# A change to a kernel

A Trainium2 kernel in raw Bass. Each change is traced through the code before it is run; then its result is given, and at the end why.

## The inputs

From the reference program:

~~~python
D_MODEL = 1024
BATCH = 1
SEQ = 512
DEPTH = 1
DEC_BATCH = 8
DEC_SEQ = 1
PAST_LEN = 1024
PAGE_SIZE = 128
MIX_WIDTH = D_MODEL
CONV_CH = MIX_WIDTH // 2
CONV_K = 31
HEAD_DIM = 64
N_HEADS = (MIX_WIDTH - CONV_CH) // HEAD_DIM
N_KV = 2
GQA_R = N_HEADS // N_KV
ROT_DIM = HEAD_DIM // 4
ROPE_THETA = 500000.0
CMP_LEN = 32
CMP_STRIDE = 16
CMP_HIDDEN = 2 * HEAD_DIM
SEL_BLOCK = 64
N_SEL = 16
WINDOW = 512
Q_BLOCK = 64
D_FF = 4 * D_MODEL
N_IN = 2 * CONV_CH + N_HEADS * HEAD_DIM + 6 * N_KV * HEAD_DIM + 3 * N_HEADS
EPS = 1e-6
NEG = -1e30
kernel_name = 'hymba_conformer_nsa_decode_step'
~~~

The reference program's inputs, by name, type and shape:

~~~text
x_prompt: float32 [1, 512, 1024]
x_sample: float32 [8, 1, 1024]
cache_k_cmp: float32 [1, 80, 128, 2, 64]
cache_v_cmp: float32 [1, 80, 128, 2, 64]
cache_k_sel: float32 [1, 80, 128, 2, 64]
cache_v_sel: float32 [1, 80, 128, 2, 64]
cache_k_win: float32 [1, 8, 512, 2, 64]
cache_v_win: float32 [1, 8, 512, 2, 64]
cache_conv: float32 [1, 8, 30, 512]
page_table: int32 [8, 8]
g_pre_mix: float32 [1, 1024]
w_in: float32 [1, 1024, 2328]
conv_w: float32 [1, 31, 512]
conv_b: float32 [1, 512]
conv_ln_g: float32 [1, 512]
conv_ln_b: float32 [1, 512]
cmp_k_w1: float32 [1, 32, 64, 128]
cmp_k_b1: float32 [1, 128]
cmp_k_w2: float32 [1, 128, 64]
cmp_k_pe: float32 [1, 32, 64]
cmp_v_w1: float32 [1, 32, 64, 128]
cmp_v_b1: float32 [1, 128]
cmp_v_w2: float32 [1, 128, 64]
cmp_v_pe: float32 [1, 32, 64]
w_out: float32 [1, 1024, 1024]
g_post_mix: float32 [1, 1024]
g_pre_ffn: float32 [1, 1024]
w_up: float32 [1, 1024, 4096]
w_down: float32 [1, 4096, 1024]
g_post_ffn: float32 [1, 1024]
~~~

## The kernel

This version passes the check below. Parts that the changes do not touch are left out, as marked.

~~~python
from contextlib import ExitStack
import numpy as np
import concourse.bass as bass
from concourse import mybir
F32 = mybir.dt.float32
F32R = mybir.dt.float32r
BF16 = mybir.dt.bfloat16
I32 = mybir.dt.int32
U32 = mybir.dt.uint32
ALU = mybir.AluOpType
ACT = mybir.ActivationFunctionType
AX = mybir.AxisListType
P = 128
D = 1024
KT = D // P
TP = 512
NS = 8
T = TP + NS
HT = T // 2
QT = TP // P
CH = 512
CT = CH // P
# ... lines 23 to 25 left out
G = 2
# ... lines 27 to 41 left out
V_GPRE, V_CB, V_LG, V_LB, V_GPOST, V_GPRE2, V_GPOST2 = 0, 8, 12, 16, 20, 28, 36
V_B1, V_CW, V_PE = 44, 46, 46 + CT * TAPS
N_VEC = V_PE + 32
# ... lines 45 to 64 left out
DA_CMP, DA_SS, DA_WE, DA_PT, DA_OD, DA_OH = 1, 2, 3, 4, 5, 7
# ... lines 66 to 68 left out
DV_CMAX, DV_PN, DV_DROP, DV_SMAX, DV_WMAX, DV_PS, DV_P = 7, 11, 20, 22, 23, 29, 33
DP_PN, DP_IM1, DP_IM2, DP_PTS, DP_PT, DP_OT = 1, 2, 3, 4, 5, 6
PC_DONE = 10
TV_SUM, TV_XC = 3, 4
TV_NRM = TV_XC + CT + 1
def hymba_step(nc, A):
    ctx = ExitStack()
    with ctx:
        def psum(name):
            return ctx.enter_context(nc.psum_tensor(name, [P, 2, 512], F32))
        def sem(name):
            return ctx.enter_context(nc.semaphore(name))
# ... lines 81 to 100 left out
        vec = sb("vec", [P, N_VEC])
# ... lines 102 to 107 left out
        sq = [sb(f"sq{i}", [P, T]) for i in range(2)]
# ... lines 109 to 120 left out
        oH, oL, od = b["oH"], b["oL"], b["od"]
        rks, rkw = ([b[n][:, i, :] for i in range(2)] for n in ("rks", "rkw"))
        actH = [(cH if k < CT else oH)[:, k % CT, :] for k in range(KT)]
        actL = [(cL if k < CT else oL)[:, k % CT, :] for k in range(KT)]
# ... lines 125 to 138 left out
        inproj = [("sg", [P, T], F32), ("zr0", [P, T], F32), ("zr1", [P, T], F32), ("zr2", [P, T], F32),
                  ("t1", [P, T], F32), ("t2", [P, T], F32), ("kf0", [P, T], F32), ("kf1", [P, T], F32),
                  ("ktok", [P, 4, QT + 1, P], F32), ("gT", [24, T], F32),
                  ("wg", [P, KT * 24], F32), ("wgH", [P, KT * 24], F32R), ("wgL", [P, KT * 24], F32R),
                  ("XP", [P, 2, 8, 68], F32)]
        attn = [("KTb0", [P, 1536], F32), ("KTb1", [P, 1536], F32), ("PT", [P, 864], F32), ("PTn", [8, 128], F32), ("osel", [P, 8], F32),
# ... lines 145 to 150 left out
        probs = [("Pb1", [P, G, 512], F32), ("Pb2", [P, G, 512], F32), ("PTb1", [P, G, 512], F32),
                 ("PcT", [P, 2, TP], F32)]
# ... lines 153 to 172 left out
        (uP, yC, qT, kT, knew, vtok, gtok) = (out[n] for n, _, _ in mixer)
        (sg, zr0, zr1, zr2, t1, t2, kf0, kf1, ktok, gT, wg, wgH, wgL, XP) = (out[n] for n, _, _ in inproj)
        zr, kf = [zr0, zr1, zr2], [kf0, kf1]
        first_w = yC[:, :, :].rearrange("p c t -> p (c t)")
        psq = [zr0, zr1, zr2, t1, t2, kf0, kf1, sg]
        (KTb0, KTb1, PT, PTn, osel, Ss, Sw, Pd, Sc0, pnT, im1, im2, sb0, tj, tg, gB, nw, dsm, Qc, Qpad,
         smc, smx, sms, smr) = (out[n] for n, _, _ in attn)
        Pb1, Pb2, PTb1, PcT = (out[n] for n, _, _ in probs)
        XH = out["XH"]
        KTb = [KTb0, KTb1]
        Pb = [KTb0[:, 0:1024].rearrange("p (g n) -> p g n", g=G), Pb1, Pb2]
        PTb = [KTb1[:, 0:1024].rearrange("p (g n) -> p g n", g=G), PTb1]
# ... lines 185 to 190 left out
        sqb = [sq[0]] + [sq[1] if k % 2 else rb for k in range(1, KT)]
        hH, hL, fs, r2, rl0, rl1, h20, h21 = (out[n] for n, _, _ in ffn)
        rl, h2 = [rl0, rl1], [h20, h21]
        sqb2 = [sq[0]] + [sq[1] if k % 2 else h20 for k in range(1, KT)]
# ... lines 195 to 202 left out
        PA, PB, PR, PS = psum("PA"), psum("PB"), psum("PR"), psum("PS")
# ... lines 204 to 217 left out
        s_ahi = sem("block_hi_by_scalar")
# ... lines 219 to 229 left out
        s_xt, s_xh, s_xl, s_cmm = sem("x_turned"), sem("x_hi"), sem("x_lo"), sem("cmp_unit")
        s_pad, s_nws = sem("x_pads_zeroed"), sem("new_key_scores")
        s_hg, s_pm, s_pme = sem("prompt_gelu_done"), sem("prompt_cmp_out"), sem("prompt_cmp_out_used")
        s_bias, s_gelu, s_w2m, s_w2e = sem("cmp_bias"), sem("gelu_done"), sem("cmp_out"), sem("cmp_out_used")
# ... lines 234 to 237 left out
        s_dA, s_dV, s_dP = sem("dec_act"), sem("dec_dve"), sem("dec_pe")
        s_dpv = sem("dec_pv")
        s_cS, s_cX, s_cP, s_cT, s_cE = (sem(n) for n in ("pc_scores", "pc_exp", "pc_probs", "pc_turned", "pc_evac"))
# ... lines 241 to 247 left out
        s_tv, s_ta, s_tp = sem("tail_dve"), sem("tail_act"), sem("tail_pe")
        s_evt = sem("tile_evacuated")
        s_scaled, s_res = sem("branch_scaled"), sem("residual_added")
        s_r = sem("mlp_scale_step")
        s_fsq, s_acc, s_fg = sem("f_squared"), sem("f_squares_summed"), sem("f_gained")
# ... lines 253 to 258 stand in the diff
        s_lo19 = sem("third_mlp_block_first_half_split")
        s_fsqh, s_fgh = sem("f_half_squared"), sem("f_half_gained")
        block = ctx.enter_context(nc.Block())
# ... lines 262 to 264 left out
        def _(sp):
# ... lines 266 to 272 left out
            sp.dma_start(vec[:, :], A["vecs"]).then_inc(s_vec, 16)
# ... lines 274 to 345 left out
        def _(pool):
# ... lines 347 to 354 left out
            def split(b, s, raw_count, n_split, free_sem=None, free_count=0):
# ... lines 356 to 361 left out
                pool.tensor_tensor(wL[1 - s][:, :], wraw[s][:, :], wH[1 - s][:, :].bitcast(F32), ALU.subtract)\
# ... lines 363 to 377 left out
            for kv in range(2):
                pool.tensor_copy(XP[:, kv, :, 64:66], vec[:, V_PE + 16 * kv:V_PE + 16 * kv + 16]
# ... lines 380 to 386 left out
            pool.tensor_tensor(wgL[:, :], wg[:, :], wgH[:, :].bitcast(F32), ALU.subtract).then_inc(s_wgs, 1)
# ... lines 388 to 416 left out
            gather(6)
            value_load(2)
            value_load(3)
# ... lines 420 to 425 stand in the diff
                pool.tensor_tensor(wL[b % 2][:, :], wraw[b % 2][:, :], wH[b % 2][:, :].bitcast(F32), ALU.subtract)\
                    .then_inc(s_split, 1)
            pool.wait_ge(s_ahi, AHI_18 + 4)
            pool.tensor_tensor(llo, wraw[0][:, 0:BW // 2], w19h[:, 0:BW // 2].bitcast(F32), ALU.subtract)\
                .then_inc(s_lo19, 1)
            pool.tensor_tensor(hlo, wraw[0][:, BW // 2:BW], w19h[:, BW // 2:BW].bitcast(F32), ALU.subtract)\
# ... lines 432 to 437 stand in the diff
                for e in range(2):
                    split(19, e, 16 * (9 + i), 2 * i + e, s_grp, 28 + 4 * i + 2 * e)
            for k in range(1, 6):
# ... lines 441 to 450 left out
        def _(act):
# ... lines 452 to 472 left out
            def block_hi(b):
# ... lines 474 to 478 left out
                act.activation(wH[b % 2][:, :], wraw[b % 2][:, :], ACT.Copy).then_inc(s_ahi, 1)
# ... lines 480 to 488 left out
            for k in range(4, KT):
                act.activation(first_w[:, k * 2 * P:(k + 1) * 2 * P], wraw[0][:, k * 2 * P:(k + 1) * 2 * P], ACT.Copy,
                               scale=vec[:, V_GPRE + k:V_GPRE + k + 1]).then_inc(s_gwa, 1)
            block_hi(B_IN + 1)
            for k in range(KT):
                act.wait_ge(s_nt, k + 1)
                act.activation(actH[k], sq[k % 2][:, :], ACT.Copy).then_inc(s_nh, 1)
            load_table(ACT.Sigmoid)
            def tok_evac(c):
                act.wait_ge(s_tok, c + 1)
                dst = vtok[:, (c - 3) // 2] if c in (3, 5) else ktok[:, TOKSLOT[c]]
                act.activation(dst[:, 0:QT, :], PS[:, 0, :].rearrange("p (t d) -> p t d", t=QT), ACT.Copy)\
                    .then_inc(s_tokA, 1)
            def store_tok(c):
                act.wait_ge(s_tokA, c + 1)
                act.wait_ge(s_tokD, c + 1)
                src = vtok[:, (c - 3) // 2] if c in (3, 5) else ktok[:, TOKSLOT[c]]
                act.dma_start(A["p_rows"][c].rearrange("(t p) d -> p t d", p=P), src[:, 0:QT, :])\
                    .then_inc(s_kcd if c < 2 else s_tokst, 16)
                dst = A["s_rows"][c] if c < 4 else A["s_win"][c - 4][:, WIN - 1, :]
                act.dma_start(dst, src[0:NS, QT, :]).then_inc(s_tokst, 16)
            def key_copies(bi, kfi):
                act.wait_ge(s_rope, kfi + 1)
                act.activation(kT[:, bi, :], kf[kfi % 2][:, 0:TP], ACT.Copy).then_inc(s_kzc, 1)
                act.activation(knew[:, bi, :], kf[kfi % 2][:, TP:T], ACT.Copy).then_inc(s_kzc, 1)
            def prompt_chunks():
# ... lines 515 to 517 left out
                for kv, own in enumerate((kf[0], zr[1])):
                    for jj in range(2):
                        h = slice(jj * HD, (jj + 1) * HD)
                        for g, src in ((jj, own[h, 0:TP]), (1 - jj, PR[h, kv, :])):
                            act.activation(XP[h, kv, :, g * 32:(g + 1) * 32],
                                           src.rearrange("p (c t j) -> p t c j", t=8, j=2)[:, :, :, jj], ACT.Copy)\
# ... lines 524 to 526 left out
            for n in range(N_Z):
# ... lines 528 to 538 left out
                else:
# ... lines 540 to 549 left out
                    act.activation(zr[z % 3][:, :].rearrange("p (a b) -> p a b", a=2), PZ[n % 2][:, :, 0:HT],
                                   ACT.Copy, scale=(HD ** -0.5 if z >= 6 else 1.0)).then_inc(s_z, 1)
# ... lines 552 to 573 left out
            def x_evac(u, i):
# ... lines 575 to 577 left out
                act.activation(XH[:, u % 2, 512 * i:512 * i + 512].rearrange("p (j n) -> p j n", j=2),
                               PR[:, i % 2, :].rearrange("p (j n) -> p j n", j=2), ACT.Copy).then_inc(s_xh, 1)
            def gelu(u):
                kv = u // 4
                act.wait_ge(s_cmm, u + 1)
                if u >= 2:
                    act.wait_ge(s_w2m, u - 1)
                act.activation(hc[u % 2][:, :], PB[:, ACC_BANK[u], 0:256], ACT.Gelu_apprx_tanh,
                               bias=biasc[:, kv:kv + 1]).then_inc(s_gelu, 1)
            def key_evac(b, q):
# ... lines 588 to 590 left out
                act.activation(KTb[b % 2][:, 512 * q:512 * q + 512], PS[:, 0, :], ACT.Copy).then_inc(s_ktA, 1)
            def score_evac(hb, c):
# ... lines 593 to 596 left out
                act.activation(dst, PA[32 * src:32 * src + 32, hb, :], ACT.Copy).then_inc(s_scx, 1)
# ... lines 598 to 613 left out
            for i in range(4):
                x_evac(5, i)
                if i == 1:
                    act.wait_ge(s_dV, DV_CMAX)
                    act.activation(Sc0[:, 0:63], PS[0:64, 1, 160:223], ACT.Exp, bias=dsm[:, 0:1],
                                   accum_out=dsm[:, 1:2]).then_inc(s_dA, 1)
            gelu(4)
            def square_conv(t):
                act.wait_ge(s_tv, TV_XC + t)
                if t >= 2:
                    act.wait_ge(s_tp, t)
                act.activation(sq[t % 2][:, :], yC[:, t, :], ACT.Square).then_inc(s_ta, 1)
# ... lines 626 to 635 left out
            act.activation(rb[:, :].rearrange("p (a b) -> p a b", a=2), PA[:, :, 0:HT], ACT.Sqrt, bias=epsc[:, :])\
                .then_inc(s_ta, 1)
            x_evac(7, 0)
            x_evac(7, 1)
            act.wait_ge(s_dV, DV_SMAX)
            act.activation(Ss[:, 0:PAST + 1], Ss[:, 0:PAST + 1], ACT.Exp, bias=dsm[:, 8:9], accum_out=dsm[:, 9:10])\
                .then_inc(s_dA, 1)
            act.wait_ge(s_dV, DV_WMAX)
            act.activation(Sw[:, 0:WIN + 1], Sw[:, 0:WIN + 1], ACT.Exp, bias=dsm[:, 4:5], accum_out=dsm[:, 5:6])\
                .then_inc(s_dA, 1)
# ... lines 646 to 649 left out
            gelu(6)
            act.wait_ge(s_dP, DP_PTS)
            act.activation(PT[:, 0:512], PR[:, 0, :], ACT.Copy).then_inc(s_dA, 1)
# ... lines 653 to 670 stand in the diff
                if s >= LAG:
                    u = s - LAG
                    r, br, i = PAIRS[u]
# ... lines 674 to 676 left out
                    act.activation(PTb[u % 2][:, :, 0:(i + 1) * P], PR[:, :, 0:(i + 1) * P], ACT.Copy)\
                        .then_inc(s_ev, 1)
                if s < N_PAIRS:
                    r, br, i = PAIRS[s]
                    act.wait_ge(s_mx, s + 1)
                    for g in range(G):
# ... lines 683 to 694 stand in the diff
                if s >= PER_R + LAG + 2 and s % PER_R == LAG + 2 and s < N_PAIRS:
                    rr = s // PER_R - 1
                    act.wait_ge(s_pv, PER_R * (rr + 1))
                    act.activation(actH[CT + rr][:, 0:TP], PS[:, rr % 2, :], ACT.Copy).then_inc(s_oh, 1)
            act.wait_ge(s_pv, N_PAIRS)
            act.activation(actH[KT - 1][:, 0:TP], PS[:, 1, :], ACT.Copy).then_inc(s_oh, 1)
# ... lines 701 to 706 stand in the diff
                square(1, k, PZ[k % 2][:, :, 0:HT])
                if k % 2 == 1:
                    b = 15 + k // 2
                    act.wait_ge(s_raw[b % 2], 16 * (7 if b == 15 else 8))
                    act.activation(wH[b % 2][:, :], wraw[b % 2][:, :], ACT.Copy).then_inc(s_ahi, 1)
            act.wait_ge(s_raw[0], 16 * 9)
            act.activation(w19h, wraw[0][:, :], ACT.Copy).then_inc(s_ahi, 1)
# ... lines 714 to 720 left out
            def hi_half(k, hf):
                c = slice(hf * HT, (hf + 1) * HT)
                act.wait_ge(s_res, KT * hf + k + 1)
                act.activation(actH[k][:, c], xT[:, k, c], ACT.Copy, scale=vec[:, V_GPRE2 + k:V_GPRE2 + k + 1])\
# ... lines 725 to 736 left out
            for fh in range(2):
                act.dma_start(A["s_win"][fh][:, 0:WIN - 1, :], A["win_rows"][fh][:, 1:WIN, :]).then_inc(s_out, 16)
                def hidden(j, c, h_dst):
                    f = 16 * fh + 4 * j + c
                    act.wait_ge(s_evt, 8 + 8 * fh + f + 1)
                    if not isinstance(j, int) or fh or f >= 2:
                        act.wait_ge(s_hl, f - 1)
                    act.activation(h2[c % 2][:, :], rl[c % 2][:, :], ACT.Square).then_inc(s_h2, 1)
                    act.wait_ge(s_h2, f + 1)
                    act.activation(h_dst, h2[c % 2][:, :], ACT.Copy).then_inc(s_hh, 1)
# ... lines 747 to 752 left out
                if fh == 0:
                    act.wait_ge(s_hl, 16)
# ... lines 755 to 757 left out
            act.wait_ge(s_hl, 32)
            fsq = [rl0, h21, h20, h21, h20, h21, sq[0], sq[1]]
            for k in range(KT - 2):
# ... lines 761 to 764 left out
                act.activation(fs[:, k, :], fs[:, k, :], ACT.Copy, scale=vec[:, V_GPOST2 + k:V_GPOST2 + k + 1])\
                    .then_inc(s_fg, 1)
            def f_half(k, hf):
# ... lines 768 to 773 left out
                act.activation(fs[:, k, c], fs[:, k, c], ACT.Copy, scale=vec[:, V_GPOST2 + k:V_GPOST2 + k + 1])\
# ... lines 775 to 783 left out
        def _(dve):
# ... lines 785 to 787 left out
            def add_square(norm, k):
# ... lines 789 to 791 left out
                dve.tensor_tensor(sq[0][:, :], sq[0][:, :], (sqb if norm == 1 else sqb2)[k][:, :], ALU.add)\
# ... lines 793 to 797 left out
            def norm_lo(k):
                dve.wait_ge(s_nh, k + 1)
                dve.tensor_tensor(actL[k], sq[k % 2][:, :], actH[k].bitcast(F32), ALU.subtract).then_inc(s_nl, 1)
            def block_lo(b):
                dve.wait_ge(s_ahi, b - 2)
                dve.tensor_tensor(wL[b % 2][:, :], wraw[b % 2][:, :], wH[b % 2][:, :].bitcast(F32), ALU.subtract)\
# ... lines 804 to 809 left out
            for k in range(4):
                dve.tensor_scalar(first_w[:, k * 2 * P:(k + 1) * 2 * P], wraw[0][:, k * 2 * P:(k + 1) * 2 * P],
                                  vec[:, V_GPRE + k:V_GPRE + k + 1], None, ALU.mult).then_inc(s_gwd, 1)
            rinv(1, 1)
            for k in range(KT):
# ... lines 815 to 818 left out
                dve.scalar_tensor_tensor(out=sq[k % 2][:, :], in0=xT[:, k, :], scalar=vec[:, V_GPRE + k:V_GPRE + k + 1],
# ... lines 820 to 832 left out
            def tap(t, cols):
# ... lines 834 to 836 left out
                if k == 0:
                    first = vec[:, V_CB + t:V_CB + t + 1].broadcast_to([P, cols.stop - cols.start])
# ... lines 839 to 867 left out
            def rope(z):
# ... lines 869 to 875 left out
                dve.tensor_tensor(t2[:, :].rearrange("p (a b) -> p a b", a=2), PR[:, :, 0:HT],
# ... lines 877 to 887 left out
            def tok_evac_s(c):
                dve.wait_ge(s_tok, c + 1)
                dst = vtok[0:NS, (c - 3) // 2] if c in (3, 5) else ktok[0:NS, TOKSLOT[c]]
                dve.tensor_copy(dst[:, QT, :], PS[0:NS, 1, 0:P]).then_inc(s_tokD, 1)
            for n in range(N_Z + 2):
                if n < 8:
                    if n % 2 == 1:
# ... lines 895 to 897 left out
                        if n == 1:
                            dve.tensor_tensor(sg[:, :].rearrange("p (a b) -> p a b", a=2), PR[:, :, 0:HT],
# ... lines 900 to 925 left out
            dve.tensor_copy(gtok[:, 0:QT, :], PS[:, 0, 0:96].rearrange("p (t j) -> p t j", t=QT)).then_inc(s_gtk, 1)
            dve.tensor_copy(gtok[0:NS, QT, :], PS[0:NS, 0, 96:120]).then_inc(s_gtk, 1)
            dve.wait_ge(s_rope, 7)
            for kv in range(2):
                conv_some(3 + kv)
                dve.wait_ge(s_pcm, kv + 1)
                dve.tensor_tensor(biasc[:, kv:kv + 1], PA[:, kv, 64:65], vec[:, V_B1 + kv:V_B1 + kv + 1], ALU.add)\
# ... lines 933 to 937 left out
            def x_lo(u, i):
                dve.wait_ge(s_xh, 4 * u + i + 1)
                dve.tensor_tensor(XL[:, u % 2, 512 * i:512 * i + 512].rearrange("p (j n) -> p j n", j=2),
                                  PR[:, i % 2, :].rearrange("p (j n) -> p j n", j=2),
                                  XH[:, u % 2, 512 * i:512 * i + 512].bitcast(F32).rearrange("p (j n) -> p j n", j=2),
                                  ALU.subtract).then_inc(s_xl, 1)
# ... lines 944 to 947 left out
                dve.tensor_copy(KTb[b % 2][:, 512:1024], PS[:, 1, :]).then_inc(s_ktD, 1)
            def cmp_out_evac(u):
                kv, pr = divmod(u, 4)
# ... lines 951 to 962 stand in the diff
                    h = slice(rr * 64 + g * 32, rr * 64 + (g + 1) * 32)
                    dve.tensor_copy(vcBD[h, rr, g * HD:(g + 1) * HD], PS[h, 1, 0:HD]).then_inc(s_pme, 1)
            dve.memset(Qc[:, :], 0.0).then_inc(s_q, 1)
            dve.memset(Qpad[:, :], 0.0).then_inc(s_q, 1)
            dve.wait_ge(s_q, 2)
            for g in range(G):
                h = slice(g * HD, (g + 1) * HD)
                src = qT[h, :, TP:T]
                dve.tensor_copy(Qc[h, :].rearrange("p (b g r) -> p g r b", b=NS, g=G)[:, g], src).then_inc(s_q, 1)
# ... lines 972 to 974 left out
            def v(ins):
                ins.then_inc(s_dV, 1)
                nv[0] += 1
                dve.wait_ge(s_dV, nv[0])
# ... lines 979 to 983 left out
            p4 = Pc.rearrange("p (i h n) -> p i h n", i=QT, h=NH)
            p3 = Pc.rearrange("p (h n) -> p h n", n=32)
            vis, visb = (C(c, 128).rearrange("p (i n) -> p i n", i=QT).unsqueeze(2).broadcast_to([P, QT, NH, 32])
# ... lines 987 to 991 left out
            x_lo(0, 2)
            x_lo(0, 3)
# ... lines 994 to 996 left out
            for bi, S_, col in ((0, Ss, PAST), (1, Sw, WIN)):
                v(dve.tensor_tensor(nw[:, bi, :], PS[0:64, 1, bi * 8:bi * 8 + 8], C(C_BM, 8, 0, 64), ALU.mult))
                v(dve.tensor_reduce(S_[:, col:col + 1], nw[:, bi, :], AX.X, ALU.add))
            assert nv[0] == DV_CMAX - 1
            def sample_conv():
                for t in range(CT):
                    w = vec[:, V_CW + t * TAPS:V_CW + (t + 1) * TAPS].unsqueeze(1).broadcast_to([P, NS, TAPS])
                    dve.tensor_tensor(ctmp[:, t], uS[:, t, :, :], w, ALU.mult).then_inc(s_ys, 1)
                dve.wait_ge(s_ys, CT)
                dve.tensor_reduce(yC[:, :, TP:T], ctmp[:, :, :, :], AX.X, ALU.add).then_inc(s_ys, 1)
                dve.wait_ge(s_ys, CT + 1)
                dve.tensor_tensor(yC[:, :, TP:T], yC[:, :, TP:T],
                                  vec[:, V_CB:V_CB + CT].unsqueeze(2).broadcast_to([P, CT, NS]), ALU.add)\
                    .then_inc(s_ys, 1)
            tv = [0]
            def tvi(ins, wait=True):
                ins.then_inc(s_tv, 1)
                tv[0] += 1
                if wait:
                    dve.wait_ge(s_tv, tv[0])
            for u in range(4):
                key_evac(2 * u)
                x_lo(u + 1, 0)
                conv_some(2)
                if u >= 1:
                    cmp_out_evac(u - 1)
                x_lo(u + 1, 1)
                if u == 0:
                    cv(dve.tensor_reduce(cmx, p3, AX.X, ALU.max))
                    cv(dve.tensor_tensor(p3, p3, cmx.unsqueeze(2).broadcast_to([P, 32, 32]), ALU.subtract))
                conv_some(2)
                key_evac(2 * u + 1)
                x_lo(u + 1, 2)
                conv_some(2)
                x_lo(u + 1, 3)
# ... lines 1032 to 1038 left out
            tvi(dve.tensor_tensor(ysm[:, :], yC[:, 0, :], yC[:, 1, :], ALU.add))
            tvi(dve.tensor_tensor(ysm[:, :], ysm[:, :], yC[:, 2, :], ALU.add))
            tvi(dve.tensor_tensor(ysm[:, :], ysm[:, :], yC[:, 3, :], ALU.add))
            assert tv[0] == TV_SUM
            dve.memset(PT[:, 832:864], 0.0).then_inc(s_sel, 1)
            dve.tensor_reduce(osel[:, :], ident[:, :].rearrange("p (j n) -> p n j", j=4)[:, 0:8, :], AX.X, ALU.add)\
                .then_inc(s_sel, 1)
            cmp_out_evac(3)
            x_lo(5, 0)
            x_lo(5, 1)
# ... lines 1049 to 1051 left out
            x_lo(5, 2)
            dve.wait_ge(s_dA, DA_CMP)
# ... lines 1054 to 1058 left out
            x_lo(5, 3)
            dve.wait_ge(s_dP, DP_PN)
            v(dve.tensor_copy(pnT[:, :], PS[0:64, 1, 64:128]))
            dve.wait_ge(s_tp, 1)
            for t in range(CT):
                y3 = yC[:, t, :].rearrange("p (a b) -> p a b", a=2)
                tvi(dve.tensor_tensor(y3, y3, PA[:, :, 0:HT], ALU.subtract), wait=False)
                if t == 0:
                    dve.wait_ge(s_dP, DP_IM1)
                    v(dve.tensor_copy(im1[:, :], PS[0:64, 1, 128:144]))
            assert tv[0] == TV_XC - 1 + CT
            x_lo(6, 0)
            cmp_out_evac(4)
            x_lo(6, 1)
            dve.wait_ge(s_dP, DP_IM2)
# ... lines 1074 to 1081 left out
            x_lo(6, 2)
            x_lo(6, 3)
# ... lines 1084 to 1092 left out
            x_lo(7, 0)
            cmp_out_evac(5)
            x_lo(7, 1)
            for a_ in range(2):
                v(dve.tensor_scalar(Pd[:, a_, :], Sc0[:, :], gB[:, 0:1], C(C_PAR + a_, 1, 0, 64), ALU.mult, ALU.mult))
            for bi, S_, n_, o, na in ((0, Ss, PAST, 8, DA_SS), (1, Sw, WIN, 4, DA_WE)):
                dve.wait_ge(s_dA, na)
                v(dve.tensor_scalar_max(dsm[:, o + 2:o + 3], dsm[:, o + 1:o + 2], 1e-30))
                v(dve.reciprocal(dsm[:, o + 3:o + 4], dsm[:, o + 2:o + 3]))
                v(dve.tensor_scalar(S_[:, 0:n_ + 1], S_[:, 0:n_ + 1], dsm[:, o + 3:o + 4], gB[:, 1 + bi:2 + bi],
                                    ALU.mult, ALU.mult))
                v(dve.tensor_scalar(nw[:, bi, :], C(C_BM, 8, 0, 64), S_[:, n_:n_ + 1], None, ALU.mult))
# ... lines 1105 to 1119 stand in the diff
            cv(dve.tensor_scalar_max(csum, csum, 1e-30))
            cv(dve.reciprocal(cinv, csum))
            for g in range(G):
                cinv_g = cinv.rearrange("p (i r g) -> p i r g", i=QT, r=R)[:, :, :, g]
                cv(dve.tensor_tensor(cinv_g, cinv_g, gtok[:, 0:QT, g * R:(g + 1) * R], ALU.mult))
# ... lines 1125 to 1135 stand in the diff
                    dve.wait_ge(s_S, s + 1)
                    dve.tensor_reduce(smx[:, 2 * s:2 * s + 2], PZ[s % 2][:, :, 0:(i + 1) * P], AX.X, ALU.max,
                                      negate=True).then_inc(s_mx, 1)
                if s >= 1:
# ... lines 1140 to 1146 left out
                    dve.wait_ge(s_sm, 2 * u + 2)
                    for g in range(G):
                        gc = 8 * (1 + br) + g * R + r
# ... lines 1150 to 1161 stand in the diff
                if s >= PER_R + LAG + 2 and s % PER_R == LAG + 2 and s < N_PAIRS:
                    rr = s // PER_R - 1
                    dve.wait_ge(s_oh, rr + 1)
                    dve.tensor_tensor(actL[CT + rr][:, 0:TP], PS[:, rr % 2, :], actH[CT + rr][:, 0:TP].bitcast(F32),
                                      ALU.subtract).then_inc(s_ol, 1)
            dve.wait_ge(s_oh, R)
# ... lines 1168 to 1173 stand in the diff
                dve.wait_ge(s_grp, N_Z + k + 1)
                dve.wait_ge(s_sq, k + 1)
                dve.tensor_scalar(mixT[:, k, :].rearrange("p (a b) -> p a b", a=2), PZ[k % 2][:, :, 0:HT],
                                  vec[:, V_GPOST + k:V_GPOST + k + 1], None, ALU.mult).then_inc(s_evt, 1)
                if k >= 1:
                    add_square(1, k)
            def mix_half(k, hf):
                dve.wait_ge(s_sqh, 2 * hf + k - 5)
                dve.tensor_scalar(mixT[:, k, hf * HT:(hf + 1) * HT], PZ[k % 2][:, hf, 0:HT],
                                  vec[:, V_GPOST + k:V_GPOST + k + 1], None, ALU.mult).then_inc(s_evt if hf else s_evh, 1)
            def norm_half(hf):
                c = slice(hf * HT, (hf + 1) * HT)
                dve.wait_ge(s_std, 2 + hf)
                for j in range(KT + 2):
# ... lines 1188 to 1193 left out
                    if k >= 0:
                        dve.wait_ge(s_res, KT * hf + k + 1)
                        dve.wait_ge(s_nh, KT * (1 + hf) + k + 1)
                        dve.scalar_tensor_tensor(out=actL[k][:, c], in0=xT[:, k, c],
                                                 scalar=vec[:, V_GPRE2 + k:V_GPRE2 + k + 1],
                                                 in1=actH[k][:, c].bitcast(F32), op0=ALU.mult, op1=ALU.subtract)\
# ... lines 1200 to 1217 left out
            for fh in range(2):
                def relu(j, c):
                    dve.wait_ge(s_grp, GB + 32 * fh + 4 * j + c + 1)
                    pz = (PA, PB, PR, PS)[c] if fh == 0 and isinstance(j, int) else PZ[c % 2]
                    dve.tensor_scalar(rl[c % 2][:, :].rearrange("p (a b) -> p a b", a=2), pz[:, :, 0:HT],
                                      0.0, None, ALU.max).then_inc(s_evt, 1)
                def hidden_lo(j, c, hi, lo):
                    dve.wait_ge(s_hh, 16 * fh + 4 * j + c + 1)
                    dve.tensor_tensor(lo, h2[c % 2][:, :], hi.bitcast(F32), ALU.subtract).then_inc(s_hl, 1)
# ... lines 1227 to 1272 left out
            def y_inv(hf):
                dve.wait_ge(s_std, 4 + hf)
                dve.reciprocal(PR[:, hf, 0:HT], rb[:, hf * HT:(hf + 1) * HT]).then_inc(s_rinv, 1)
                dve.wait_ge(s_rinv, 4 + hf)
            def y_scale(k, hf):
                c = slice(hf * HT, (hf + 1) * HT)
                dve.tensor_tensor(fs[:, k, c], fs[:, k, c], PR[:, hf, 0:HT], ALU.mult).then_inc(s_ym, 1)
# ... lines 1280 to 1299 left out
        def _(pe):
# ... lines 1301 to 1469 left out
            def turn_keys(b, q):
# ... lines 1471 to 1475 left out
                elif q == 1:
                    if b >= 1:
                        pe.wait_ge(s_ktD, b)
                    else:
                        pe.wait_ge(s_dV, DV_CMAX - 1)
# ... lines 1481 to 1497 left out
            def cmp_out(u):
# ... lines 1499 to 1502 left out
                if u == 4:
                    pe.wait_ge(s_dV, DV_PN + 2)
                if u == 5:
                    pe.wait_ge(s_dV, DV_PN + 3)
# ... lines 1507 to 1515 left out
                mm.then_inc(s_w2m, 1)
# ... lines 1517 to 1522 left out
            def mean_conv():
                pe.wait_ge(s_tv, TV_SUM)
# ... lines 1525 to 1528 left out
            def square_means(t):
                pe.wait_ge(s_tv, TV_XC - 1 + CT)
                pe.wait_ge(s_ta, t + 1)
# ... lines 1532 to 1535 left out
            def turn_probs():
                pe.wait_ge(s_dV, DV_PS)
# ... lines 1538 to 1540 left out
                mm.then_inc(s_dP, 1)
                pe.wait_ge(s_dV, DV_P)
                for r in range(4):
                    pe.transpose(PR[:, 1, r * 64:(r + 1) * 64], Sw[:, r * P:(r + 1) * P], ident[0:64, 0:64])
                pe.transpose(PR[:, 1, 256:320], Pd[:, :, :].rearrange("p a n -> p (a n)"), ident[0:64, 0:64])
                for bi in range(2):
                    mm = pe.transpose(PS[0:8, 0, bi * 64:(bi + 1) * 64], nw[:, bi, :], ident[0:64, 0:64])
                mm.then_inc(s_dP, 1)
            def between(u, jp):
# ... lines 1550 to 1564 left out
                if (u, jp) == (4, 7):
                    pe.wait_ge(s_dV, DV_PN)
                    pe.transpose(PS[0:64, 1, 64:128], Sc0[:, :], ident[0:64, 0:64]).then_inc(s_dP, 1)
                if (u, jp) == (5, 0):
                    pe.wait_ge(s_dV, DV_PN + 1)
                    pe.matmul(PS[0:64, 1, 128:144], pnT[:, :], C(C_OV, 16, 0, 64), start=True, stop=True)\
                        .then_inc(s_dP, 1)
                if (u, jp) == (5, 3):
                    pe.wait_ge(s_dV, DV_PN + 2)
                    pe.wait_ge(s_w2e, 5)
                    pe.matmul(PS[0:64, 1, 144:160], C(C_RS, 64, 0, 64), im1[:, :], start=True, stop=True)\
                        .then_inc(s_dP, 1)
# ... lines 1577 to 1613 left out
            for g in range(G):
# ... lines 1615 to 1624 left out
            for i in range(QT):
# ... lines 1626 to 1634 left out
            for bi in range(2):
                pe.matmul(PS[0:64, 1, bi * 8:bi * 8 + 8], Qc[:, :], knew[:, bi, :], start=True, stop=True)
            pe.matmul(PS[0:64, 1, 16:40], C(C_EB, 64, 0, 8), gtok[0:8, QT, :], start=True, stop=True)\
# ... lines 1638 to 1640 left out
            pe.wait_ge(s_dA, DA_PT)
            pe.wait_ge(s_dV, DV_P + 2)
            pe.wait_ge(s_sel, 2)
            for b in range(NS):
# ... lines 1645 to 1654 left out
                for n, (c0, rows) in enumerate(chunks):
                    q = 32 * (n % 4)
                    mm = pe.matmul(PS[q:q + 32, b // 4, (b % 4) * P:(b % 4 + 1) * P],
# ... lines 1658 to 1664 stand in the diff
                            c = (i % 2) * 256 + rp * P
                            mm = pe.transpose(PR[:, i // 2, c:c + P], Pc[:, i * 256 + rp * P:i * 256 + (rp + 1) * P],
                                              ident[:, :])
                    mm.then_inc(s_cT, 1)
            pe.wait_ge(s_ta, CT + 1)
            pe.wait_ge(s_initd, 2)
            for s in range(N_PAIRS + LAG + 1):
                u, w = s - LAG, s - LAG - 1
                if s < N_PAIRS:
                    r, br, i = PAIRS[s]
                    if s >= 2:
                        pe.wait_ge(s_ex, 2 * (s - 1))
# ... lines 1677 to 1694 stand in the diff
                    if u >= 1:
                        pe.wait_ge(s_ev, u)
                    for g in range(G):
                        for j in range(i + 1):
                            mm = pe.transpose(PR[:, g, j * P:(j + 1) * P], Pb[u % 3][:, g, j * P:(j + 1) * P], ident[:, :])
# ... lines 1700 to 1705 stand in the diff
                              skip_group_check=True)
                if s < N_PAIRS:
                    r, br, i = PAIRS[s]
                    for g in range(G):
# ... lines 1710 to 1713 left out
                if w >= 0:
                    r, br, i = PAIRS[w]
                    pe.wait_ge(s_ev, w + 1)
                    for j in range(i + 1):
                        for g in range(G):
                            mm = pe.matmul(PS[g * HD:(g + 1) * HD, r % 2, i * P:(i + 1) * P],
# ... lines 1720 to 1726 stand in the diff
                b = B_OUT + k // 2
                pe.wait_ge(s_split, SPLITS(b))
                if k >= 2:
                    pe.wait_ge(s_evt, k - 1)
                group(b % 2, k % 2, PZ[k % 2], actH, actL)
            pe.wait_ge(s_split, SPLITS(16))
            pe.wait_ge(s_evt, 5)
            half_group(0, 0, PA, actH, actL, 0, s_hlf)
            pe.wait_ge(s_evt, 6)
            half_group(0, 1, PB, actH, actL, 0, s_hlf)
            half_group(0, 0, PA, actH, actL, 1, s_grp)
            half_mean(0, ((s_add, 5, sq[0]), (s_sqh, 1, rl0), (s_sqh, 2, rl1)))
            half_group(0, 1, PB, actH, actL, 1, s_grp)
            half_mean(1, ((s_add, 5, sq[0]), (s_sqh, 3, rl0), (s_sqh, 4, rl1)))
# ... lines 1741 to 1743 left out
            first4 = ((wH[1], wL[1], 0, PA), (wH[1], wL[1], 1, PB), (w18h, w18l, 0, PR), (w18h, w18l, 1, PS))
            for hf in range(2):
                cols = slice(hf * HT, (hf + 1) * HT)
                pe.wait_ge(s_std, 2 + hf)
                for k in range(KT):
# ... lines 1749 to 1751 left out
                    for h_, l_, c, pz in first4:
                        w = slice(k * 2 * P + c * P, k * 2 * P + (c + 1) * P)
                        for i, (W_, X_) in enumerate(((h_, actH), (h_, actL), (l_, actH))):
# ... lines 1755 to 1759 left out
            for fh in range(2):
                for q in range(2):
                    j = 1 - fh
                    pe.wait_ge(s_split, SPLITS(B_FFN) - 1 + 16 * fh + 2 * j + q)
                    for c in range(2):
# ... lines 1765 to 1768 left out
                        else:
                            pe.wait_ge(s_evt, 24 * fh + 4 * j + 2 * q + c + 7)
                            group((B_FFN + q) % 2, c, PZ[c], actH, actL)
                with pe.Fori(2 - fh, 4) as j:
                    for q in range(2):
                        pe.wait_ge(s_split, SPLITS(B_FFN) - 1 + 16 * fh + 2 * j + q)
                        for c in range(2):
                            pe.wait_ge(s_evt, 24 * fh + 4 * j + 2 * q + c + 7)
                            group((B_FFN + q) % 2, c, PZ[c], actH, actL)
                def down(mp, q):
                    s = (B_FFN + q) % 2
                    pe.wait_ge(s_split, SPLITS(B_FFN) - 1 + 16 * fh + 8 + 2 * mp + q)
                    pe.wait_ge(s_hl, 16 * fh + 8 * q + 8)
# ... lines 1782 to 1792 left out
            pe.wait_ge(s_hl, 32)
# ... lines 1794 to 1798 left out
            half_mean(0, ((s_acc, 5, rl0), (s_fsqh, 1, sq[0]), (s_fsqh, 2, sq[1])))
            half_group(s, 1, PB, hHk, hLk, 1, s_grp, KT, False)
            half_mean(1, ((s_acc, 5, rl0), (s_fsqh, 3, sq[0]), (s_fsqh, 4, sq[1])))
def kernel(**inputs):
# ... lines 1803 to 1810 left out
    def chunks(n):
        return x[n].reshape(-1, STRIDE, G, HD).transpose(0, 2, 1, 3).reshape(-1, STRIDE * P)
# ... lines 1813 to 1821 left out
    q_w = w_in[:, 2 * CH:c1].reshape(D, G, R, HD).transpose(0, 2, 1, 3).reshape(D, NH * HD)
    blocks += [q_w[:, 0:2 * P], q_w[:, 2 * P:]]
    blocks = w1s + [tiles(b).reshape(P, BW) for b in blocks] + w1s
    att = w_out[CH:].reshape(G, R, HD, D).transpose(1, 0, 2, 3).reshape(NH * HD, D)
# ... lines 1826 to 1910 left out
~~~

## The check

Each version is built for the chip and then run in the instruction-level simulator with its race detector on. The run must end, and the outputs must be finite and agree with the reference within bounds. A version can fail by a data race, a semaphore race, a deadlock, NaN or inf, wrong values, a read of memory that it has not written, or a refusal by the build. The simulator fills memory that was never written with NaN and refuses most reads of bytes that still belong to an earlier tile.

## Change 1, to the kernel above

~~~diff
--- before.py
+++ after.py
@@ -253,6 +253,7 @@
         s_ym, s_yd, s_ypm, s_yp = sem("y_scaled_dve"), sem("y_dve"), sem("y_scaled_pool"), sem("y_pool")
         s_h2, s_hh, s_hl = sem("h_squared"), sem("h_hi"), sem("h_lo")
         s_warm = sem("table_loaded")
+        s_cvh, s_cvl = sem("conv_hi"), sem("conv_lo")
         s_hlf, s_evh, s_sqh, s_w18, s_x1 = (sem(n) for n in (
             "first_half_done", "half_evacuated", "half_squared", "second_mlp_block_split", "x_normed"))
         s_r18 = sem("second_mlp_block_loaded")
@@ -420,6 +421,13 @@
             gather(7)
             for b in range(4, NS):
                 value_load(b)
+            pool.wait_ge(s_w2m, 8)
+            pool.wait_ge(s_cT, 1)
+            for t in range(CT):
+                pool.wait_ge(s_ta, CT + 2 + t)
+                pool.tensor_copy(actH[t], yC[:, t, :]).then_inc(s_cvh, 1)
+                pool.wait_ge(s_cvh, t + 1)
+                pool.tensor_tensor(actL[t], yC[:, t, :], actH[t].bitcast(F32), ALU.subtract).then_inc(s_cvl, 1)
             for n, b in enumerate((15, 16, 17)):
                 pool.wait_ge(s_ahi, AHI_18 + 1 + n)
                 pool.wait_ge(s_grp, 20 + 2 * n)
@@ -432,6 +440,7 @@
                 .then_inc(s_split, 1)
             pool.wait_ge(s_nl, 3 * KT)
             split(20, 1, 16 * 9, 1, s_grp, 26)
+            pool.wait_ge(s_hl, 4)
             split(21, 0, 16 * 10, 2, s_grp, 28)
             split(22, 1, 16 * 10, 3, s_grp, 34)
             with pool.Fori(2, (N_BLOCKS - 19) // 2) as i:
@@ -653,18 +662,12 @@
             gelu(7)
             for t in range(CT):
                 act.wait_ge(s_tv, TV_NRM + t)
-                if t >= 2:
-                    act.wait_ge(s_tv, TV_NRM + CT + t - 2)
-                act.activation(sq[t % 2][:, :], yC[:, t, :], ACT.Silu, scale=vec[:, V_LG + t:V_LG + t + 1],
+                act.activation(yC[:, t, :], yC[:, t, :], ACT.Silu, scale=vec[:, V_LG + t:V_LG + t + 1],
                                bias=vec[:, V_LB + t:V_LB + t + 1]).then_inc(s_ta, 1)
-                act.wait_ge(s_ta, CT + 2 + 2 * t)
-                act.activation(actH[t], sq[t % 2][:, :], ACT.Copy).then_inc(s_ta, 1)
-                if t == 1:
-                    act.wait_ge(s_cT, 1)
-                    act.activation(PcT[:, :, :].rearrange("p c (i q) -> p i c q", i=QT),
-                                   PR[:, :, :].rearrange("p a (i c q) -> p (a i) c q", i=2, c=2), ACT.Copy)\
-                        .then_inc(s_cE, 1)
             load_table(ACT.Exp)
+            act.wait_ge(s_cT, 1)
+            act.activation(PcT[:, :, :].rearrange("p c (i q) -> p i c q", i=QT),
+                           PR[:, :, :].rearrange("p a (i c q) -> p (a i) c q", i=2, c=2), ACT.Copy).then_inc(s_cE, 1)
             act.wait_ge(s_dpv, NS)
             act.activation(od[:, :].rearrange("p (a b) -> p a b", a=2), PS[:, :, :], ACT.Copy).then_inc(s_dA, 1)
             for s in range(N_PAIRS + LAG):
@@ -683,12 +686,12 @@
                         act.activation(Pb[s % 3][:, g, 0:(i + 1) * P], PZ[s % 2][:, g, 0:(i + 1) * P], ACT.Exp,
                                        bias=smx[:, 2 * s + g:2 * s + g + 1], accum_out=sms[:, 2 * s + g:2 * s + g + 1])\
                             .then_inc(s_ex, 1)
-                if s == 1:
+                if s == 3:
                     act.wait_ge(s_dP, DP_OT)
                     for g in range(G):
                         h = slice(g * HD, (g + 1) * HD)
                         act.activation(oH[h, :, TP:T],
-                                       PR[h, 0, 0:64].rearrange("p (b g r) -> p g r b", b=NS, g=G)[:, g], ACT.Copy)\
+                                       PS[h, 1, 0:64].rearrange("p (b g r) -> p g r b", b=NS, g=G)[:, g], ACT.Copy)\
                             .then_inc(s_dA, 1)
                 if s in (8, 16):
                     block_hi(13 if s == 8 else 14)
@@ -701,6 +704,7 @@
             load_table(ACT.Sqrt)
             act.wait_ge(s_cst2, 32)
             act.wait_ge(s_r18, 16)
+            act.wait_ge(s_cvl, CT)
             act.activation(w18h, raw18, ACT.Copy).then_inc(s_ahi, 1)
             for k in range(KT - 2):
                 act.wait_ge(s_grp, N_Z + k + 1)
@@ -951,12 +955,12 @@
                 dve.wait_ge(s_w2m, u + 1)
                 dst = vcS[:, pr, :] if kv else kcS[:, pr * P:(pr + 1) * P]
                 dve.tensor_copy(dst, PS[:, 1, 256 + P * (u % 2):256 + P * (u % 2) + P]).then_inc(s_w2e, 1)
-            x_lo(0, 0)
-            x_lo(0, 1)
             dve.wait_ge(s_pm, 1)
             for g in range(G):
                 h = slice(g * HD, (g + 1) * HD)
                 dve.tensor_copy(kcBD[h, g * 32:(g + 1) * 32], PS[h, 0, g * 32:(g + 1) * 32]).then_inc(s_pme, 1)
+            x_lo(0, 0)
+            x_lo(0, 1)
             dve.wait_ge(s_pm, 2)
             for rr in range(2):
                 for g in range(G):
@@ -1105,15 +1109,15 @@
                 assert nv[0] == (DV_P if bi else DV_PS)
             x_lo(7, 2)
             x_lo(7, 3)
-            cmp_out_evac(6)
             dve.wait_ge(s_ta, CT + 1)
             tvi(dve.reciprocal(rb[:, :], rb[:, :]))
+            dve.wait_ge(s_dP, DP_PT)
+            v(dve.tensor_copy(PT[:, 512:832], PR[:, 1, 0:320]))
+            v(dve.tensor_copy(PTn[:, :], PS[0:8, 0, 0:128]))
+            cmp_out_evac(6)
             for t in range(CT):
                 tvi(dve.tensor_tensor(yC[:, t, :], yC[:, t, :], rb[:, :], ALU.mult), wait=False)
             assert tv[0] == TV_NRM - 1 + CT
-            dve.wait_ge(s_dP, DP_PT)
-            v(dve.tensor_copy(PT[:, 512:832], PR[:, 1, 0:320]))
-            v(dve.tensor_copy(PTn[:, :], PS[0:8, 0, 0:128]))
             dve.wait_ge(s_cX, 1)
             cv(dve.tensor_tensor(p4, p4, vis, ALU.mult))
             cv(dve.tensor_reduce(csum, p3, AX.X, ALU.add))
@@ -1125,11 +1129,6 @@
             cv(dve.tensor_tensor(p3, p3, cinv.unsqueeze(2).broadcast_to([P, 32, 32]), ALU.mult))
             assert nc_[0] == PC_DONE
             cmp_out_evac(7)
-            for t in range(CT):
-                dve.wait_ge(s_ta, CT + 1 + 2 * (t + 1))
-                if t == 0:
-                    dve.wait_ge(s_cT, 1)
-                tvi(dve.tensor_tensor(actL[t], sq[t % 2][:, :], actH[t].bitcast(F32), ALU.subtract), wait=False)
             for s in range(N_PAIRS + 1):
                 if s < N_PAIRS:
                     r, br, i = PAIRS[s]
@@ -1150,12 +1149,12 @@
                         dve.tensor_scalar(Pb[u % 3][:, g, 0:(i + 1) * P], Pb[u % 3][:, g, 0:(i + 1) * P],
                                           smr[:, 2 * u + g:2 * u + g + 1], gtok[:, i, gc:gc + 1], ALU.mult, ALU.mult)\
                             .then_inc(s_pn, 1)
-                if s == 2:
+                if s == 5:
                     dve.wait_ge(s_dA, DA_OH)
                     for g in range(G):
                         h = slice(g * HD, (g + 1) * HD)
                         v(dve.tensor_tensor(oL[h, :, TP:T],
-                                            PR[h, 0, 0:64].rearrange("p (b g r) -> p g r b", b=NS, g=G)[:, g],
+                                            PS[h, 1, 0:64].rearrange("p (b g r) -> p g r b", b=NS, g=G)[:, g],
                                             oH[h, :, TP:T].bitcast(F32), ALU.subtract))
                 if s in (10, 18):
                     block_lo(13 if s == 10 else 14)
@@ -1168,6 +1167,7 @@
             dve.tensor_tensor(actL[KT - 1][:, 0:TP], PS[:, 1, :], actH[KT - 1][:, 0:TP].bitcast(F32), ALU.subtract)\
                 .then_inc(s_ol, 1)
             dve.wait_ge(s_cst2, 32)
+            dve.wait_ge(s_cvl, CT)
             dve.wait_ge(s_ahi, AHI_18)
             dve.tensor_tensor(w18l, raw18, w18h.bitcast(F32), ALU.subtract).then_inc(s_w18, 1)
             for k in range(KT - 2):
@@ -1658,7 +1658,7 @@
                                    PT[:, c0 + b * 8:c0 + b * 8 + 32], rows, start=(n < 4), stop=(n >= len(chunks) - 4),
                                    skip_group_check=True)
                 mm.then_inc(s_dpv, 1)
-                if b == 3:
+                if b == 7:
                     pe.wait_ge(s_cV, PC_DONE)
                     for i in range(QT):
                         for rp in range(2):
@@ -1677,18 +1677,17 @@
                     for g in range(G):
                         pe.matmul(PZ[s % 2][:, g, i * P:(i + 1) * P], identb[:, :], maskb[:, :], start=True, stop=False,
                                   skip_group_check=True)
-                if s == 1:
+                if s == 3:
                     pe.wait_ge(s_dA, DA_OD)
-                    pe.wait_ge(s_cE, 1)
                     for bi in range(2):
-                        pe.matmul(PR[:, 0, 0:64], vtok[0:8, bi, QT, :], PTn[0:8, bi * 64:(bi + 1) * 64],
+                        pe.matmul(PS[:, 1, 0:64], vtok[0:8, bi, QT, :], PTn[0:8, bi * 64:(bi + 1) * 64],
                                   start=(bi == 0), stop=False, skip_group_check=True)
                     for b in range(NS):
-                        mm = pe.matmul(PR[:, 0, b * 8:(b + 1) * 8], od[:, b * P:(b + 1) * P], osel[:, :],
+                        mm = pe.matmul(PS[:, 1, b * 8:(b + 1) * 8], od[:, b * P:(b + 1) * P], osel[:, :],
                                        start=False, stop=True, skip_group_check=True)
                     mm.then_inc(s_dP, 1)
                 if s == LAG:
-                    pe.wait_ge(s_dV, DV_P + 4)
+                    pe.wait_ge(s_cE, 1)
                 if 0 <= u < N_PAIRS:
                     r, br, i = PAIRS[u]
                     pe.wait_ge(s_pn, 2 * u + 2)
@@ -1700,6 +1699,10 @@
                     mm.then_inc(s_T, 1)
                 if w >= 0 and w % PER_R == 0:
                     r = PAIRS[w][0]
+                    if r == 0:
+                        pe.wait_ge(s_dA, DA_OD)
+                    if r == 1:
+                        pe.wait_ge(s_dV, DV_P + 4)
                     if r >= 2:
                         pe.wait_ge(s_ol, r - 1)
                     pe.matmul(PS[:, r % 2, :], vcBD[:, r % 2, :], PcT[:, r // 2, :], start=True, stop=False,
@@ -1720,7 +1723,7 @@
                                            vtok[:, br, j, g * HD:(g + 1) * HD], PTb[w % 2][:, g, j * P:(j + 1) * P],
                                            start=False, stop=(j == i), skip_group_check=True)
                     mm.then_inc(s_pv, 1)
-            pe.wait_ge(s_tv, TV_NRM - 1 + 2 * CT)
+            pe.wait_ge(s_cvl, CT)
             pe.wait_ge(s_ol, R)
             pe.wait_ge(s_ex, 2 * N_PAIRS)
             for k in range(KT - 2):
~~~

### Trace

1. The hunks in order:
- New semaphores s_cvh and s_cvl.
- Pool gains a loop over t=0..3 that waits s_w2m 8, s_cT 1 and s_ta CT+2+t, then writes actH[t] and actL[t] from yC.
- Pool waits s_hl 4 before split(21).
- Act runs Silu in place on yC with one s_ta increment per t; the PcT copy moves after load_table(Exp).
- The oH copy moves to s==3 and reads PS bank 1.
- Act waits s_cvl before w18h.
- DVE does the kcBD copies before x_lo(0,0) and x_lo(0,1).
- DVE moves the PT and PTn copies and cmp_out_evac(6) ahead of the yC normalisation, with cmp_out_evac(6) after the copies.
- DVE loses its actL loop; the oL subtraction moves to s==5 on PS bank 1.
- DVE waits s_cvl before w18l.
- PE does the Pc transposes after b==7, writes the OT product at s==3 into PS[:,1,0:64], waits s_cE at s==LAG, waits DA_OD at r==0 and DV_P+4 at r==1, and waits s_cvl CT at the end.

2. Counts of s_tv and s_ta. TV_NRM = 4+4+1 = 9. The sums reach 3, the subtractions 7, the reciprocal 8, the normalisations 9 to 12. Act waits 9+t before Silu t. s_ta stands at CT+1 = 5 after Sqrt, so Silu makes it 6, 7, 8, 9. Pool waits CT+2+t = 6, 7, 8, 9, which matches. The removed DVE loop had raised s_tv to 16, and PE's printed wait for 16 is replaced by s_cvl 4. No other printed wait needs s_tv above 12 or s_ta above 9. SP's lines are left out, so that side rests on printed lines only.

3. Is the in-place Silu safe? Each yC[:, t, :] is written by DVE at s_tv 9+t, by Act after that wait, and read by Pool after s_ta. DVE's next normalisation touches another t. The sample columns TP:T are in the slice, as sample_conv wrote them before the sums. Input and output have one address and one shape, so no shifted overlap arises.

4. Pool's hi and lo. actL reads actH, which the same engine just wrote. The Trainium skill says consecutive Pool instructions are no barrier between the Q7 cores, and here `pool.wait_ge(s_cvh, t + 1)` stands between the two. All operands are SBUF, so the ban on PSUM for this engine is not touched. The subtraction has the form of the existing wL one with `.bitcast(F32)`. PE reads all columns only after `pe.wait_ge(s_cvl, CT)`.

5. What lived in cH and cL before? Allocation is left out. Formerly actH[0] followed gelu(7), and actL[0] followed s_cT. Pool now has s_ta (hence gelu(7) and all DVE work up to the normalisation), s_w2m 8 and s_cT. That is at least as late as each former write. For later reuse of yC, Act and DVE both wait s_cvl before w18h, w18l and mixT. Where raw18's load lands, and its gate, are unseen.

6. Does Pool close a cycle? s_cT comes from PE after b==7, which needs value loads, and those precede the new loop in Pool order. PE there waits PC_DONE, ten steps, of which DVE finishes the last seven from s_cX without needing Pool's loop. Afterwards Pool waits s_ahi AHI_18+1, which follows Act's w18h, which needs s_cvl 4, already given. No loop.

7. The wait s_hl 4 before split(21). Units 0..3 come from `first4`, that is wH[1], wL[1], w18h and w18l. Static j=1 uses blocks 19 and 20, and both are split before this wait. Act's `s_hl, f - 1` with two h2 buffers keeps the lo at most about two units behind. The fourth lo therefore needs at most early units of j=1, not block 21. DVE's exact order is left out, but the two buffers h2 and rl bound it.

8. DVE waits DP_PT before cmp_out_evac(6). Could PE need s_w2e 7 before DP_PT? Act issues gelu(7) after waiting DP_PTS, and cmp_out(7) needs that gelu. So turn_probs begins before cmp_out(7), and its second half is in the same function. cmp_out(6) cannot need evacuation 6. DV_P is reached before x_lo(7,2). The cycle does not form through these lines. The copies read PR bank 1 and PS bank 0, and PE's value products wait DV_P+2 before writing PS bank 0.

9. Transposes after b==7. They fill both PR banks; DA_PT and DV_P+2 were waited before b=0, so both PT readers are done. Bank 1 of PS, written from b=4, was read by cmp_out_evac(7) after PC_DONE; the old order at b==3 did not cover that read either, so any wait lies in the omitted lines about s_w2e, and its need is unchanged. Act copies PcT after s_cT, and PE's first reuse of PR is u=0 at s==LAG, after s_cE 1. PcT's first reader comes at w=0, one trip later.

10. OT in PS bank 1. At s==3 PE waits DA_OD = 5, so Act's read of both PS banks is over. The first matmul has start, covering columns 0:64 over all 128 partitions; the eight od products add to those columns. The r=0 accumulation lies in bank 0 and opens after DA_OD; a start clears its own bank only, as the skill states, so the two groups do not clear each other. r=1 opens bank 1 at w=8 and waits DV_P+4, both oL steps. Act's oH at s==3 needs DP_OT = 6, and DVE's oL at s==5 needs DA_OH = 7, so the two readers of bank 1 do not meet.

11. Does that order run? PE at s=3 needs s_ex 4, the exponentials of s=0 and 1. Act at s=3 needs OT of the same PE trip, issued before the scores of s=3. DVE at s=5 needs scores up to 5, long before w=8 at s=LAG+9. That DVE trip then frees r=1. First, middle and last trips proceed.

12. kcBD before x_lo(0,0). DVE now waits s_pm 1 with no x_lo done. If PE turned x(0,2) into PR bank 0 before the first prompt output, it would need x_lo(0,0), and a deadlock would follow. PE's order there is left out. The old DVE order had both s_pm waits before x_lo(0,2), which fits an order where only x(0,0) and x(0,1) come early. s_pm 2 still comes after both x_lo. Nothing printed makes the cycle; it stays open.

13. DVE no longer waits s_cT before its main loop. Its first writes are smx, then Pb after Act's exponentials, and Act waited s_cT and s_dpv. Dropping sq as Silu scratch leaves no reader of it.

14. Forecast: no fault follows from the printed lines. The riskiest access is OT sharing PS bank 1 with the r=1 accumulation, closed by `pe.wait_ge(s_dV, DV_P + 4)`. The remaining doubt is the moved s_pm wait (hang) and unseen reuse of yC (race). The version should pass.

Verdict before the run: it passes the check (chance of passing: 77 in 100).

### Result

The version passed the check. It also gave the right result on a Trainium2 chip.

## Why change 1 passed

A near version failed with a data race:

~~~text
RaceCondition: Single-core race (core 0)
WRITE(hH) without proper synchronization with prior op READ(yC) which is Pool instruction #45, but this WRITE is only synchronized with Pool instructions through #21.
Prior Instruction I-310 :  PL TensorTensor wait:S[conv_hi]>=1 out=[dt.float32r@cL_set:[[2080, 128], [1, 520]]] in=[dt.float32@yC_set:[[2080, 128], [1, 520]], dt.float32@cH_set:[[2080, 128], [1, 520]]] op=AluOpType.subtract  update:S[conv_lo]++1
[cut]
~~~

From that version to this one:

~~~diff
--- before.py
+++ after.py
@@ -705,4 +705,5 @@
             act.wait_ge(s_cst2, 32)
             act.wait_ge(s_r18, 16)
+            act.wait_ge(s_cvl, CT)
             act.activation(w18h, raw18, ACT.Copy).then_inc(s_ahi, 1)
             for k in range(KT - 2):
@@ -1167,4 +1168,5 @@
                 .then_inc(s_ol, 1)
             dve.wait_ge(s_cst2, 32)
+            dve.wait_ge(s_cvl, CT)
             dve.wait_ge(s_ahi, AHI_18)
             dve.tensor_tensor(w18l, raw18, w18h.bitcast(F32), ALU.subtract).then_inc(s_w18, 1)
~~~

The risky spot is the new Pool reader of yC. Before the change Silu read yC on Act, and no convolution split on Pool read it. Now `pool.tensor_tensor(actL[t], yC[:, t, :], ...)` reads it late, and memory under yC is reused by later stages.

The near version lacked `act.wait_ge(s_cvl, CT)` before `act.activation(w18h, raw18, ACT.Copy)` and its twin on DVE before w18l. Its message names a WRITE(hH) against the READ(yC) of Pool instruction #45, I-310, whose `S[conv_hi]>=1` marks it as t = 0. The two names therefore share bytes (from the message; the allocation is left out). The writer is not printed. It is likely the w18l subtraction on DVE: it is the first write after the wait added there, and later DVE writes follow `s_grp`, which PE raises only after its own `pe.wait_ge(s_cvl, CT)`.

CT is 4 and each actL increments s_cvl once, so the wait covers all eight Pool reads of yC, the four actH copies and the four actL subtractions. On DVE, `s_ahi` at AHI_18 likely carries the same order once Act waits; that wait alone was not run. The rule comes from the message: a write needs a synchronised path from another engine's earlier read of the same bytes.

The trace in hindsight. The forecast was right. Step 5 decided it: "Act and DVE both wait s_cvl before w18h, w18l and mixT" is the real protection, though the trace did not name hH. Step 1 is false where it says DVE moves "cmp_out_evac(6) ahead of the yC normalisation": it already stood ahead, and it moved later, behind the reciprocal and the PT and PTn copies. The pass settles, for the simulator, step 12's doubt about the moved `s_pm` wait and the doubt about unseen reuse of yC. Steps 5, 7, 9 and 12 rested partly on left-out lines: the allocation, the order of hidden_lo on DVE, the `s_w2e` waits and PE's order of the x turns against the prompt outputs.

To carry over. When a late read of a buffer moves to another engine, find the first write by any engine to whatever later shares those bytes, and check that a wait on the new reader's completion count comes before it.
